# A change to a kernel

A Trainium2 kernel in raw Bass. Each change is traced through the code before it is run; then its result is given, and at the end why.

## The inputs

From the reference program:

~~~python
D_MODEL = 1024
BATCH = 1
SEQ = 512
DEPTH = 1
CHUNK = 64
EPS = 1e-6
A_HEADS = 8
A_KV_HEADS = 2
A_HEAD_DIM = 64
A_GROUP = A_HEADS // A_KV_HEADS
A_WINDOW = 128
A_WINDOW_CHUNKS = A_WINDOW // CHUNK
REL_BUCKETS = 32
REL_MAX_DIST = 128
B_HEADS = 4
B_KEY_DIM = 128
B_VAL_DIM = 128
B_CONV = 4
B_CONV_CH = 2 * B_HEADS * B_KEY_DIM + B_HEADS * B_VAL_DIM
MEM_LEN = 256
X_HEADS = 4
X_HEAD_DIM = 128
N_GROUPS = 4
EXPERTS_PER_GROUP = 8
N_EXPERTS = N_GROUPS * EXPERTS_PER_GROUP
TOP_K_IN_GROUP = 2
D_EXPERT = 256
IN_SIZES = (A_HEADS * A_HEAD_DIM, A_KV_HEADS * A_HEAD_DIM, A_KV_HEADS * A_HEAD_DIM,
            B_HEADS * B_KEY_DIM, B_HEADS * B_KEY_DIM, B_HEADS * B_VAL_DIM, B_HEADS * B_VAL_DIM,
            B_HEADS, B_HEADS, D_MODEL, D_MODEL)
IN_COLS = sum(IN_SIZES)
kernel_name = "hybrid_swa_gdn_hmoe_block"
~~~

The reference program's inputs, by name, type and shape:

~~~text
x: float32 [1, 512, 1024]
mem: float32 [1, 256, 1024]
rel_bias_table: float32 [32, 8]
norm_mix_g: float32 [1, 1024]
w_in: float32 [1, 1024, 4872]
a_sink: float32 [1, 8]
b_conv_w: float32 [1, 4, 1536]
b_A_log: float32 [1, 4]
b_dt_bias: float32 [1, 4]
b_norm_g: float32 [1, 128]
w_up_a: float32 [1, 512, 1024]
w_up_b: float32 [1, 512, 1024]
w_out: float32 [1, 1024, 1024]
norm_x_g: float32 [1, 1024]
norm_mem_g: float32 [1, 1024]
w_cq: float32 [1, 1024, 512]
w_ck: float32 [1, 1024, 512]
w_cv: float32 [1, 1024, 512]
w_co: float32 [1, 512, 1024]
norm_ffn_g: float32 [1, 1024]
w_group_router: float32 [1, 1024, 4]
b_group_router: float32 [1, 4]
w_expert_router: float32 [1, 1024, 32]
b_expert_router: float32 [1, 32]
w_exp_gate: float32 [1, 32, 1024, 256]
w_exp_up: float32 [1, 32, 1024, 256]
w_exp_down: float32 [1, 32, 256, 1024]
norm_final_g: float32 [1024]
~~~

## The kernel

This version passes the check below. Parts that the changes do not touch are left out, as marked.

~~~python
import itertools
from contextlib import ExitStack
import numpy as np
import concourse.bass as bass
from concourse import mybir
F32 = mybir.dt.float32
F32R = mybir.dt.float32r
I32 = mybir.dt.int32
ALU = mybir.AluOpType
ACT = mybir.ActivationFunctionType
AX = mybir.AxisListType.X
P = 128
T = 512
NT = T // P
D = 1024
KD = D // P
EPS = 1e-6
A_HEADS, A_DIM, WIN = 8, 64, 64
A_KEYS = 3 * WIN
BIAS_W = 192
B_HEADS = 4
X_HEADS = 4
MEM = 256
NM = MEM // P
BUCKETS = 32
EXPERTS, GROUPS, PER_GROUP, FE = 32, 4, 8, 256
CAP = 64
ROUNDS = T // CAP
ROUND_SLOTS = CAP * EXPERTS
SLOTS = T * EXPERTS
PAD_DEST = 1 << 20
PAD = 4096
U32 = mybir.dt.uint32
RT_SLOT = KD * 36 + 36
LEVELS = [1, 2, 4, 8, 16, 32, 64]
BANKS = 8
TURN = 32
RING = 3
CHUNK_W = 2048
UNROLL = 6
EW = 2 * KD * FE + 2 * D
TURNS, REST = divmod(EXPERTS, UNROLL)
LAST_EXPERT = EXPERTS - 1
GATES = UNROLL + 1
DEEP = 3
LAG = 4
BIG = 1e30
C_AQ, C_AK, C_BQ, C_BZ, C_AB, C_GA, C_GB = 0, 512, 768, 2304, 2816, 2824, 3848
K_ID, K_INCL, K_STRICT, K_ONES, K_M1T, K_LEVEL = 0, 1, 2, 3, 4, 5
K_COLS = (K_LEVEL + len(LEVELS)) * P
K_IOTA = K_COLS
K_GIOTA = K_IOTA + EXPERTS
K_BUCKET = K_GIOTA + GROUPS
K_SUM = K_BUCKET + BIAS_W
K_SLOT = K_SUM + 8
K_DEST = K_SLOT + CAP
K_HALF = K_DEST + 2 * NT
K_ALL = K_HALF + 1
# ... lines 59 to 87 left out
def pieces_after(job):
    k = job[0]
    if k in ("tA", "tk", "tAT", "tv"):
        return 1
    if k in ("P", "PX") and job[1] % 2:
        return 1 if job[2] < 5 else 2
    if job == ("qk", 3):
        return 1
    return 2 if k in ("u", "S") or job == ("w", 1) else 0
# ... lines 97 to 109 left out
    def chunk_pair(a, b):
        out = []
        for kind in ("G", "kk", "qk", "tA", "tk", "tAT", "tv"):
            out += [(kind, a), (kind, b)]
        for n in range(1, len(LEVELS)):
            out += [("P", a, n), ("P", b, n)]
            for c in (a, b):
                out.append(("PX", c, n))
        out += [("w", c) for c in (a, b) if c]
        for c in (a, b):
            out += [("u", c)] + [("o1", c)] * (c > 0) + [("S", c)] * (c < NT - 1) + [("o2", c)]
        return out
# ... lines 122 to 150 left out
PARTIAL = ("gp", "wp", "g0", "ra", "xw")
LATE_BANKS = {"g0": 0, "gt": 0, "k3": 2, "ls": 5, "most": 4, "kr": 6}
KEPT = ("kr", "k3")
EXP_AT = {("sc", 0, 3): 0, ("sc", 1, 3): 1, ("sc", 3, 0): 2, ("pt", 2, 3): 3}
SOFTMAX_AT = {("gb", 1): 0, ("sc", 2, 0): 1, ("sc", 3, 0): 2, ("gb", 5): 3}
ON_ACT = {"o2", "tAT", "w", "u", "ty", "ga", "gb", "pt", "pv", "aq", "ak", "av", "cq", "xs", "xp"}
COPIED_BY_DVE = (("xp", 2, 0), ("xp", 3, 0))
LAST_TILE = NT - 1
X_POOL = 2
def split(job):
    return job[0] in ("conv", "z", "ak", "aq", "gp", "ga", "gb", "ua", "ub", "wp", "wo", "cq", "co")
def low_in_place(c):
    return c[0] in ("ua", "ub") or c == ("wo", 0) or (c[0] == "w_in" and (c[1] < C_BQ or c[1] >= C_GA))
def emptied_by(job):
    if job == ("g0", NT - 1):
        return "act"
    if job[0] in PARTIAL or job[0] in KEPT:
        return None
    if job in COPIED_BY_DVE:
        return "dve"
    return "act" if job[0] in ON_ACT or job[:2] == ("hT", "ffn") else "dve"
# ... lines 172 to 198 left out
def program(nc, x, mem, rel_bias_table, norm_mix_g, w_in, a_sink, b_conv_w, b_A_log, b_dt_bias, b_norm_g,
# ... lines 200 to 239 left out
    def before_part(m):
        return split_chunks[m - 2] if m >= 2 else None
# ... lines 242 to 262 left out
        held[bank_index[job]] = job
    bias_rows = nc.dram_tensor("bias_rows", (A_HEADS, WIN, BIAS_W), F32, kind="Internal").ap()
    h_rows = nc.dram_tensor("h_rows", (T, D), F32, kind="Internal").ap()
    slot_dest = nc.dram_tensor("slot_dest", (SLOTS, 1), I32, kind="Internal").ap()
    y_half = nc.dram_tensor("y_half", (2 * 2 * T, D // 2), F32, kind="Internal").ap()
    with ExitStack() as ctx:
        def sb(name, shape, dt=F32):
            return ctx.enter_context(nc.sbuf_tensor(name, shape, dt))
        def sem(name):
            return ctx.enter_context(nc.semaphore(name))
        bank = ctx.enter_context(nc.psum_tensor("bank", [P, BANKS, 512], F32))
        xres = sb("xres", [P, NT, D])
        with nc.sbuf_tensor("y_hi", [P, KD, T], F32R) as y_hi:
            pass
        hT = sb("hT", [P, KD, T])
        rows = sb("rows", [P, 2, D])
        with nc.sbuf_tensor("ring_low", [P, RING, CHUNK_W], F32R) as ring_low:
            pass
        ring = sb("ring", [P, RING, CHUNK_W])
        cst = sb("cst", [P, K_SLOT])
        ids = sb("ids", [P, 2 * NT], I32)
        TINY = 984
        tiny = sb("tiny", [P, TINY])
        rt = sb("rt", [P, 1280])
        arena_words = 32768
        with nc.sbuf_tensor("arena", [P, arena_words], F32) as arena:
            pass
        sb("arena_below", [P, arena_words // 2])
        h_hi, h_lo = sb("h_hi", [P, KD, T], F32R), sb("h_lo", [P, KD, T], F32R)
        w_high, w_low = sb("w_high", [P, 2, CHUNK_W], F32R), sb("w_low", [P, 2, CHUNK_W], F32R)
        y_lo = w_low[:, :, :].rearrange("p b (k t) -> p (b k) t", t=T)
        tiny_at = [0]
        def cutter(buf, limit, start=0):
            top = [start] if buf is not tiny else tiny_at
            def cut(words, pattern=None, **kw):
                a = buf[:, top[0]:top[0] + words]
                top[0] += words
                assert top[0] <= limit, top[0]
                return a.rearrange(pattern, **kw) if pattern else a
            return cut
# ... lines 303 to 323 left out
        mem_rows = hT[:, 0:4, :].rearrange("p (m k) t -> p m (k t)", m=NM)
        for home, names in ((xres_flat, ("x", "at", "e", "bgk")),
                            (hT[:, :, :].rearrange("p k t -> p (k t)"), ("xt", "bv", "kd", "aqk"))):
            cut = cutter(home, KD * T)
            for name in names:
                work[name] = cut(2 * T, "p (b h l) -> p b h l", b=2, h=B_HEADS)
# ... lines 330 to 333 left out
        conv_y, conv_th = gate_a[:, 0:2, :], gate_a[:, 2:4, :]
        conv_sq = [gate_a[:, 4, :], gate_a[:, 5, :]] + [aqT[:, n, :] for n in range(4)]
        ss_rows = [akT, av[:, :, :].rearrange("p i t -> p (i t)")]
        memT = arena[:, 10240:12288].rearrange("p (k m) -> p k m", k=KD)
        cqT = arena[:, 12288:14336].rearrange("p (h t) -> p h t", h=X_HEADS)
        ckT = arena[:, 14336:15360].rearrange("p (h m) -> p h m", h=X_HEADS)
        cv = arena[:, 15360:16384].rearrange("p (m c) -> p m c", m=NM)
        hT_flat = hT[:, :, :].rearrange("p k t -> p (k t)")
        x_row = [hT_flat[:, D * t:D * t + D] for t in range(NT)]
        prob = [r.rearrange("p (h m) -> p h m", h=X_HEADS) for r in x_row]
        normed_row = x_row[0:NT - 1] + [rows[:, 1, :]]
        first_rows = rows[:, 0, 512:D]
        first_at = rows[:, 0, 0:NT * CAP].rearrange("p (t s) -> p t s", t=NT)
        x_turned = [r.rearrange("p (k t) -> p k t", k=KD) for r in x_row]
        x_row_parts = y_hi[:, :, :].rearrange("p k t -> p (k t)")
        out_lo = [x_row_parts[:, D * t + 512:D * t + D].rearrange("p (k l) -> p k l", k=4) for t in range(NT)]
        probT = [rows[:, n, :].rearrange("p (h m t) -> p h m t", h=X_HEADS, m=NM) for n in range(2)]
        gain_out = arena[:, arena_words - D:arena_words]
        cut = cutter(hT[:, :, :].rearrange("p k t -> p (k t)"), KD * T)
        rows_flat = rows[:, :, :].rearrange("p t d -> p (t d)")
        spare_row = rows_flat[:, DEEP * 512:DEEP * 512 + 512]
        xg = cut(DEEP * D, "p (b d) -> p b d", b=DEEP)[0:CAP]
        xgT = cut(2 * KD * CAP, "p (b k s) -> p b k s", b=2, k=KD)
        gated = rt[:, 0:P]
        hid = gated
        gate_th = gated
        hidT = rt[:, P:2 * P]
        ysb = rows[:, :, :].rearrange("p t (b n) -> p (t b) n", n=512)[:, 0:DEEP]
        cut = cutter(tiny, TINY)
        cols = cut(4 * KD + 48)
        gcol = {k: cols[:, KD * n:KD * n + KD] for n, k in enumerate(("mix", "x", "mem"))}
# ... lines 365 to 388 left out
        before = cut(160, "p (t e) -> p t e", t=NT + 1)
# ... lines 390 to 408 left out
        def const(k):
            return cst[:, k * P:(k + 1) * P]
        ident = const(K_ID)
        def over_heads(m):
            return m.rearrange("p (o l) -> p o l", o=1).to_broadcast([P, B_HEADS, P])
        def per_head(s, c, n=P):
            return s[:, 4 * c:4 * c + 4].rearrange("p (h o) -> p h o", o=1).to_broadcast([P, B_HEADS, n])
# ... lines 416 to 423 left out
        h_hi_ready = {k: sem("h_hi_" + k) for k in ("mix", "x", "y", "m", "ox")}
# ... lines 425 to 460 left out
        w_loaded = [sem(f"w_loaded{b}") for b in range(UNROLL)]
        down_loaded = [sem(f"down_loaded{b}") for b in range(UNROLL)]
        idx_set, gathering, turning, loading = sem("idx_set"), sem("gathering"), sem("turning"), sem("loading")
# ... lines 464 to 480 left out
            def count(s):
                counted[s.name] = counted.get(s.name, 0) + 1
                return counted[s.name]
            def mark(ins, s=own):
                ins.then_inc(s, 1)
                count(s)
            def after(ins, s=own):
                ins.then_inc(s, 1)
                eng.wait_ge(s, count(s))
            def tell(s):
                eng.sem_inc(s, 1)
                count(s)
            return after, mark, tell, counted
        def job_done(eng, job):
            eng.wait_ge(done, at[job] + 1)
        def job_empty(eng, job):
            eng.wait_ge(emptied[emptied_by(job)], nth[job])
        def chunk(c):
            return ring[:, place[c] % RING, :]
        def chunk_free(eng, c):
            if c in part_of and not low_in_place(c):
                eng.wait_ge(w_lo, part_of[c] + 1)
            else:
                job_done(eng, last_use[c])
        def parts_free(eng, m):
            if before_part(m):
                job_done(eng, last_use[before_part(m)])
        def split_columns(c):
            return slice(0, P) if c == ("w_in", C_AK) else slice(0, 256)
        def high_of_chunk(c):
            return w_high[:, part_of[c] % 2, :]
        def interleaved(c):
            return c[0] == "w_in" and c[1] < C_AK
        def landed(c):
            same = chunks[place[c] % RING:place[c] + 1:RING]
            return 16 * sum(4 if interleaved(one) else 2 for one in same)
        def low_of_chunk(c):
            return ring_low[:, place[c] % RING, :] if low_in_place(c) else w_low[:, part_of[c] % 2, :]
        def by_row(tile):
            return tile.rearrange("p (k c) -> p k c", c=256)
        def bank_of(job):
            return bank[:, bank_index[job], :]
        def columns(tile, n, odd):
            b = LEVELS[n]
            return tile.rearrange("p h (m two b) -> p h m two b", two=2, b=b)[:, :, :, int(odd), :]
        def half_bank(o, n):
            return o[:, 0:B_HEADS * P // 2].rearrange("p (h m b) -> p h m b", h=B_HEADS, b=LEVELS[n])
        def zs_of(job):
            _, n, tp = job
            return zs[:, 2 * tp:2 * tp + 2, 2 * n:2 * n + 2, :].rearrange("p t h d -> p t (h d)")
        def scores_of(t):
            n = A_KEYS if t else P
            return xres_flat[:, A_HEADS * A_KEYS * (t % 2):][:, 0:A_HEADS * n].rearrange("p (h k) -> p h k", h=A_HEADS)
        def per_a_head(t, i, n):
            return stat2[:, t % 2, 8 * i:8 * i + 8].rearrange("p (h o) -> p h o", o=1).to_broadcast([P, A_HEADS, n])
        NORM_TILES = {"mix": 0, "mem": NT, "x": NT + NM}
        LAST_HALF = slice(18, 19)
        HALF = P // 2
        def vector(v):
            return v.rearrange("(k p) -> k p", p=P)
        def everywhere(v, n):
            return v.to_broadcast([P, n])
# ... lines 543 to 561 left out
        FIRST, SMALL, LATE = 16 * len(first), 16 * len(small), 16 * len(late)
        LAST_ORDER = (0, 2, 1, 3)
        LOAD_ORDER = ((0, 0), (2, 0), (0, 1), (2, 1), (1, 0), (3, 0), (1, 1), (3, 1))
        hidT_bank = bank[:, 1, 2 * P:3 * P]
        def y_rows(t, j):
            first = (UNROLL - 2) * EW - 2 * D + (2 * t + j) * D
            return arena[:, first:first + D]
        def sum_banks(t):
            first = (0, 4, 6, 2)[t]
            return bank[:, first:first + 2, :]
        def y_total(b):
            return 16 * len(range(b, LAST_EXPERT, DEEP))
        STORES = [(t, slice(0, D)) for t in LAST_ORDER[:-1]] + [(LAST_ORDER[-1], slice(512 * h, 512 * h + 512)) for h in range(2)]
        MORE = (ROUNDS - 1) * EXPERTS
        def rounds(eng):
            with eng.Fori(1, ROUNDS, 1) as r:
                with eng.Fori(0, EXPERTS, 1) as e:
                    yield r, e, r * EXPERTS + e - EXPERTS
        block = ctx.enter_context(nc.Block())
        def chunk_source(c, lo):
            kind, c0 = c
            if kind == "ua":
                return w_up_a[0, 4 * lo:4 * lo + 256, c0:c0 + 512].rearrange("(k p) c -> p k c", p=HALF)
            if kind == "wo":
                rows_of, columns_of = slice(512 * (c0 % 2), 512 * (c0 % 2) + 512), slice(512 * (c0 // 2), 512 * (c0 // 2) + 512)
                return w_out[0, rows_of, columns_of].rearrange("(k p) c -> p k c", p=P)[lo:lo + HALF]
            w, width = {"w_in": (w_in, 256), "ub": (w_up_b, 512), "ck": (w_ck, 256),
                        "cv": (w_cv, 256), "cq": (w_cq, 256), "co": (w_co, 512)}[kind]
            return w[0, :, c0:c0 + width].rearrange("(k p) c -> p k c", p=P)[lo:lo + HALF]
        def expert_parts(e):
            def home(b):
                return arena[:, b * EW:(b + 1) * EW] if b < UNROLL - 1 else ring[:, :, :].rearrange("p r w -> p (r w)")
            n = e % GATES
            if n < UNROLL:
                gate, up = home(n)[:, 0:KD * FE], home(n)[:, KD * FE:2 * KD * FE]
            else:
                gate, up = arena[:, arena_words - KD * FE:arena_words], xres[:, 2:NT, :].rearrange("p t d -> p (t d)")
            return [gate.rearrange("p (k f) -> p k f", k=KD), up.rearrange("p (k f) -> p k f", k=KD),
                    home(e % UNROLL)[:, 2 * KD * FE:EW].rearrange("p (k n) -> p k n", k=2)]
        def expert_sources(e):
            pick = bass.ds(e, 1) if not isinstance(e, int) else slice(e, e + 1)
            return [w_exp_gate[0, pick].rearrange("o (p k) f -> (o p) k f", k=KD),
                    w_exp_up[0, pick].rearrange("o (p k) f -> (o p) k f", k=KD),
                    w_exp_down[0, pick].rearrange("o (k p) n -> (o p) k n", p=P)]
        @block.sync
        def _(sp):
            for t in range(NT):
                sp.dma_start(xres[:, t, :], x[0, t * P:(t + 1) * P, :]).then_inc(x_in[t], 16)
            def load_part(b, i):
                source = expert_sources(b)[i]
                if b == 0 and i < 2:
                    source = (w_exp_gate, w_exp_up)[i][0, 0].rearrange("(k p) f -> p k f", p=P)
                sp.dma_start(expert_parts(b)[i], source).then_inc(down_loaded[b] if i == 2 else w_loaded[b], 16)
            for n, c in enumerate(chunks):
                if n >= RING:
# ... lines 617 to 638 left out
                if n == place[("ub", 512)]:
                    job_done(sp, ("pt", NT - 1, 3))
                    for t in range(NT):
                        sp.dma_start(xres[:, t, :], x[0, t * P:(t + 1) * P, :]).then_inc(x_in[t], 16)
                if n == place[("cq", 0)]:
                    sp.wait_ge(merged_ready, KD)
                    for i in range(3):
                        load_part(0, i)
                if n == place[("co", 0)]:
                    job_done(sp, ("ck", 1, 1))
                    for i in range(3):
                        load_part(1, i)
            job_done(sp, ("cq", X_HEADS - 1))
            for i in range(3):
                load_part(3, i)
            chunk_free(sp, chunks[-1])
            for i in range(3):
                load_part(UNROLL - 1, i)
            job_done(sp, ("xs", NT - 1, 1))
            load_part(2, 0)
            job_done(sp, ("xv", NT - 1))
            load_part(2, 1)
            job_done(sp, ("co", NT - 1, 1))
            load_part(2, 2)
            sp.wait_ge(hrow_ready, NT)
            for i in range(3):
                load_part(4, i)
            def load_gate(e):
                sp.dma_start(expert_parts(e)[0], expert_sources(e)[0]).then_inc(w_loaded[e % UNROLL], 16)
            def load_up(e):
                sp.dma_start(expert_parts(e)[1], expert_sources(e)[1]).then_inc(w_loaded[e % UNROLL], 16)
            def load_down(e):
                sp.wait_ge(down_done, e + 1 - UNROLL)
                sp.dma_start(expert_parts(e)[2], expert_sources(e)[2]).then_inc(down_loaded[e % UNROLL], 16)
            load_gate(GATES - 1)
            job_done(sp, ("k3", 1))
            load_up(GATES - 1)
            for e in range(GATES, EXPERTS):
                sp.wait_ge(w_loaded[(e - 2) % UNROLL], 32 * ((e - 2) // UNROLL) + 32)
                sp.sem_inc(loading, 1)
                sp.wait_ge(gu_done, e + 1 - GATES)
                load_gate(e)
                load_up(e)
                load_down(e - 1)
            load_down(LAST_EXPERT)
            most = sp.value_load(most_i[0:1, :], min_val=0, max_val=T)
            with sp.If(most > CAP):
                sp.wait_ge(down_done, EXPERTS)
                sp.wait_ge(listed, 16 * 2 * NT)
                for r, e, n in rounds(sp):
                    sp.wait_ge(more_pe, n * 4 + 1)
                    for lo in (0, CAP):
                        sp.dma_start(y_all[lo:lo + CAP, :], slot_dest.rearrange("(s e) o -> s (e o)", e=EXPERTS)[bass.ds(r * CAP, CAP), :]).then_inc(more_idx_in, 16)
                    for part, src in zip(expert_parts(UNROLL - 1), expert_sources(e)):
                        sp.dma_start(part, src).then_inc(more_w, 16)
# ... lines 694 to 706 left out
        def _(pool):
# ... lines 708 to 710 left out
            def low_part(m):
                c = split_chunks[m]
                if not low_in_place(c):
                    parts_free(pool, m)
                pool.wait_ge(chunk_in[place[c] % RING], landed(c))
                pool.wait_ge(w_hi, m + 1)
                for kk in range(0, KD, 2):
                    low, full, high = [by_row(tile)[:, kk:kk + 2, split_columns(c)] for tile in (low_of_chunk(c), chunk(c), high_of_chunk(c).bitcast(F32))]
                    after(pool.tensor_tensor(low, full, high, ALU.subtract), w_lo if kk == KD - 2 else step["pool"])
            def low_of_hT(phase, t):
                pool.wait_ge(h_hi_ready[phase], 2 * t + 2)
                s = (slice(0, P), slice(4, KD), slice(t * P, (t + 1) * P))
                after(pool.tensor_tensor(h_lo[s], hT[s], h_hi[s].bitcast(F32), ALU.subtract), pool_lo_ready[phase])
            def totals(c):
                pool.wait_ge(oh_ready, 2 * c + 2)
                after(pool.tensor_tensor(before[:, c + 1, :], before[:, c, :], oh[2][:, c, :], ALU.add), before_ready)
                for j in range(2):
                    after(pool.tensor_scalar(dest_of[j][:, c, :], oh[j][:, c, :], dest_id[:, j * NT + c:j * NT + c + 1], None, ALU.mult), dest_ready if j else step["pool"])
            lead = chunk(split_chunks[0])
            pool.wait_ge(diag_ready, NT)
            for n in range(4):
                s = slice(n * CHUNK_W // 4, (n + 1) * CHUNK_W // 4)
                pool.wait_ge((lead_hi, w_hi)[n // 2], 1)
                after(pool.tensor_tensor(w_low[:, 0, s], lead[:, s], w_high[:, 0, s].bitcast(F32), ALU.subtract), w_lo if n == 3 else step["pool"])
            for t in range(NT):
                low_of_hT("mix", t)
# ... lines 737 to 814 left out
            def column(table, rows_of, i, b):
                e = i * UNROLL + b
                return table[rows_of, e:e + 1] if isinstance(i, int) else table[rows_of, bass.ds(e, 1)]
            def gather(i, b):
                if not isinstance(i, int) or i * UNROLL + b >= DEEP:
                    pool.wait_ge(turned, i * UNROLL + (b + 1 - DEEP))
                pool.tensor_copy(idx[b][0:CAP, :], column(idx_all, slice(0, CAP), i, b)).then_inc(idx_set, 1)
                pool.wait_ge(idx_set, i * UNROLL + b + 1)
                if isinstance(i, int) and i == 0 and b == 0:
                    return
                pool.sem_inc(gathering, 1)
                pool.indirect_dma_start(out=xg[:, b % DEEP, :], out_offset=None, in_=h_rows,
                                        in_offset=bass.IndirectOffsetOnAxis(ap=idx[b][0:CAP, :], axis=0),
                                        bounds_check=last_row, oob_is_err=False).then_inc(gathered[b], 16)
            def scatter(at_y, y, s):
                pool.indirect_dma_start(out=y_half, out_offset=bass.IndirectOffsetOnAxis(ap=at_y, axis=0),
                                        in_=ysb[:, y, :], in_offset=None, bounds_check=last_half, oob_is_err=False).then_inc(s, 16)
            def put(i, b):
                e1 = i * UNROLL + (b + 1)
                pool.tensor_copy(y_idx[b], column(y_all, slice(0, P), i, b)).then_inc(put_set, 1)
                pool.wait_ge(put_set, e1)
                pool.wait_ge(y_sb, e1 + 2)
                pool.sem_inc(gathering, 1)
                scatter(y_idx[b], b % DEEP, y_out[b % DEEP])
# ... lines 839 to 856 left out
            with pool.If(most > CAP):
# ... lines 858 to 862 left out
                for r, e, n in rounds(pool):
                    pool.wait_ge(more_idx_in, n * 32 + 32)
                    pool.tensor_copy(y_idx[1], y_all[:, bass.ds(e, 1)]).then_inc(more_idx, 1)
                    pool.wait_ge(more_idx, n * 5 + 1)
                    pool.sem_inc(gathering, 1)
                    pool.tensor_scalar(y_idx[0], y_idx[1], 2.0, half_id, ALU.mult, ALU.add).then_inc(more_idx, 1)
                    pool.wait_ge(more_idx, n * 5 + 2)
                    pool.sem_inc(gathering, 1)
                    pool.tensor_scalar(y_idx[0], y_idx[0], -2.0 * PAD, None, ALU.add).then_inc(more_idx, 1)
                    pool.tensor_scalar(idx[1][0:CAP, :], y_idx[1][0:CAP, :], float(T), float(T), ALU.is_ge, ALU.mult).then_inc(more_idx, 1)
                    pool.wait_ge(more_idx, n * 5 + 4)
                    pool.sem_inc(gathering, 1)
                    pool.tensor_tensor(idx[0][0:CAP, :], y_idx[1][0:CAP, :], idx[1][0:CAP, :], ALU.subtract).then_inc(more_idx, 1)
                    pool.wait_ge(more_idx, n * 5 + 5)
                    pool.sem_inc(gathering, 1)
                    pool.indirect_dma_start(out=xg[:, 0, :], out_offset=None, in_=h_rows,
                                            in_offset=bass.IndirectOffsetOnAxis(ap=idx[0][0:CAP, :], axis=0),
                                            bounds_check=last_row, oob_is_err=False).then_inc(more_gathered, 16)
                    pool.wait_ge(more_y, n + 2)
                    pool.sem_inc(gathering, 1)
                    scatter(y_idx[0], 0, more_out)
                    pool.wait_ge(more_out, n * 16 + 16)
            for n in range(2):
                own, two = slice(14 + 2 * n, 16 + 2 * n), slice(2 * n, 2 * n + 2)
                v, y, y2 = var[:, two], rstd[:, own], newton[:, two]
                pool.wait_ge(squared, 17 + 2 * n)
# ... lines 889 to 895 left out
        def _(pe):
            def chunk_here(c):
                pe.wait_ge(chunk_in[place[c] % RING], landed(c))
            def sums(o, pairs):
                for n, (l, r) in enumerate(pairs):
                    ins = pe.matmul(o, l, r, start=(n == 0), stop=(n == len(pairs) - 1))
                return ins
            def split_sums(o, pairs, count=None, place=0):
                count = count or len(pairs)
                for n, ((l_hi, l_lo), (r_hi, r_lo)) in enumerate(pairs, place):
                    pe.matmul(o, l_hi, r_hi, start=(n == 0), stop=False)
                    pe.matmul(o, l_hi, r_lo, start=False, stop=False)
                    ins = pe.matmul(o, l_lo, r_hi, start=False, stop=(n == count - 1))
                return ins
            def w_parts(c, kk, lo, n, k=KD):
                start = kk * (CHUNK_W // k) + lo
                return [part[:, start:start + n] for part in (high_of_chunk(c), low_of_chunk(c))]
            def y_parts(kk):
                return y_hi[:, kk, :], y_lo[:, kk, :]
            def out_parts(kk, t):
                return h_hi[:, kk, t * P:(t + 1) * P], out_lo[t][:, kk, :]
            def h_parts(kk, columns=slice(0, T)):
                return h_hi[:, kk, columns], h_lo[:, kk, columns]
            def wide(c, k=KD):
                return chunk(c).rearrange("p (k c) -> p k c", k=k)
            def emit(job):
                k, o = job[0], bank_of(job)
                oh4 = o.rearrange("p (h l) -> p h l", h=4)
                for c in chunks_of(job) if job != ("z", 0, 0) else []:
                    if split(job):
                        pe.wait_ge(w_hi, part_of[c] + 1)
                        pe.wait_ge(w_lo, part_of[c] + 1)
                    else:
                        chunk_here(c)
                c0 = chunks_of(job)[0] if chunks_of(job) else None
                if k == "vec":
# ... lines 932 to 981 left out
                if job == ("z", 0, 0):
                    pe.wait_ge(w_hi, 1)
                    for t in range(2):
                        to, tok = o[:, 256 * t:256 * t + 256], slice(t * P, (t + 1) * P)
                        pe.wait_ge(h_hi_ready["mix"], 2 * t + 2)
                        for h_of, w_of in ((h_hi, 0), (h_hi, 1), (h_lo, 0)):
                            if h_of is h_lo:
# ... lines 989 to 996 left out
                if k == "z":
                    if job == ("z", 0, 1):
                        pe.wait_ge(h_hi_ready["mix"], 2 * NT)
                        pe.wait_ge(h_lo_ready["mix"], NT)
                        pe.wait_ge(pool_lo_ready["mix"], NT)
# ... lines 1002 to 1127 left out
                if k == "cq":
                    h = job[1]
                    pe.wait_ge(h_hi_ready["x"], 2 * NT)
                    pe.wait_ge(h_lo_ready["x"], 2 * NT - X_POOL)
                    pe.wait_ge(pool_lo_ready["x"], X_POOL)
# ... lines 1133 to 1154 left out
                if k == "co":
                    _, t, n = job
                    job_empty(pe, ("xv", t))
                    pe.wait_ge(h_hi_ready["ox"], t + 1)
                    return split_sums(o, [(out_parts(kk, t), w_parts(c0, kk, 0, 512, 4)) for kk in range(4)])
                if k == "rt":
# ... lines 1161 to 1224 left out
            def turn(b, s):
                pe.sem_inc(turning, 1)
                for kk in range(KD):
                    src = xg[:, b % DEEP, :].rearrange("p (d k) -> p k d", k=KD)[:, kk, :]
                    ins = pe.transpose(bank[:, 0, CAP * kk:CAP * kk + CAP], src, ident[0:CAP, 0:CAP])
                ins.then_inc(s, 1)
            def turn_rows(i, b):
                pe.wait_ge(gathered[b], 16 * i + (16 if b else 0))
                turn(b, turned)
            def gate_up(e, x, s):
                gate, up, _ = expert_parts(e)
                for kk in range(KD):
                    for half in range(2):
                        for n, w in enumerate((gate, up)):
                            ins = pe.matmul(bank[CAP * half:CAP * half + CAP, 1, P * n:P * n + P], xgT[:, x, kk, :],
                                            w[:, kk, P * half:P * half + P], start=(kk == 0 and n == 0), stop=(kk == KD - 1),
                                            skip_group_check=True)
                ins.then_inc(s, 1)
            def down_rows(b, o, s):
                down = expert_parts(b)[2]
                for kk in range(2):
                    for half in range(2):
                        ins = pe.matmul(bank[CAP * half:CAP * half + CAP, o, :], hidT[:, CAP * kk:CAP * kk + CAP],
                                        down[:, kk, 512 * half:512 * half + 512], start=(kk == 0), stop=(kk == 1))
                ins.then_inc(s, 1)
            def expert(i, b, turn_next, turn_last=False):
                e1 = i * UNROLL + b + 1
                pe.wait_ge(w_loaded[b], 32 * i + 32)
                pe.wait_ge(turned_sb, e1)
                gate_up(e1 - 1, b % 2, gu_done)
# ... lines 1255 to 1312 left out
        def _(act):
            after, _, _, _ = steps(act, step["act"])
            def copy(o, i, s, scale=1.0):
                after(nc.scalar.activation(o, i, ACT.Copy, scale=scale), s)
            for dst, src in first:
                act.dma_start(dst, src).then_inc(first_in, 16)
            def high_part(m):
                c = split_chunks[m]
                parts_free(act, m)
                act.wait_ge(chunk_in[place[c] % RING], landed(c))
                copy(*(by_row(tile)[:, :, split_columns(c)] for tile in (high_of_chunk(c), chunk(c))), w_hi)
            def high_of_hT(phase, t):
                if phase == "x":
                    job_done(act, ("wo", 1, t))
                for q in range(2):
                    job_empty(act, ("hT", phase, t, q))
                    copy(h_hi[:, 4 * q:4 * q + 4, t * P:(t + 1) * P], hT[:, 4 * q:4 * q + 4, t * P:(t + 1) * P], h_hi_ready[phase])
# ... lines 1330 to 1348 left out
            def x_square(t):
                n = NORM_TILES["x"] + t
                job_empty(act, ("wo", 1, t))
                after(nc.scalar.activation(rows[:, t % 2, :], xres[:, t, :], ACT.Square, accum_out=squares[:, n:n + 1]), squared)
            norm_rows("mix", NT, lambda t: xres[:, t, :])
            for n, job in enumerate(jobs):
# ... lines 1355 to 1427 left out
                if k == "pt":
                    g = c
                    if g < 2:
                        copy(pt_own[:, 4 * g:4 * g + 4, :], oh4, e)
                    else:
                        copy(pt_prev[HALF:P, 4 * (g - 2):4 * (g - 2) + 4, :], oh4[HALF:P], e)
                if k == "pv":
                    copy(yaT[:, :, c * P:(c + 1) * P], oh4, e)
                if k == "G":
                    act.wait_ge(diff_ready, c + 1)
                    after(nc.scalar.activation(work["e"][:, c % 2], work["e"][:, c % 2], ACT.Exp), dec_exp)
                if k == "tAT":
                    copy(work["at"][:, c % 2], oh4, e)
                if k == "w":
                    copy(work["w"][:, c % 2], oh4, e, scale=-1.0)
                if k == "u":
                    copy(u_sb[:, :, :], oh4, e)
                if k == "ty":
                    copy(ybT[:, :, c * P:(c + 1) * P], oh4, e)
                if job in (("gb", 6), ("cv", 0)):
                    n, y, need = (0, yaT, ("pv", NT - 1)) if k == "cv" else (1, ybT, ("ty", NT - 1))
                    job_empty(act, need)
                    if n == 0:
                        job_done(act, ("hT", "mem", NM - 1, 1))
                    copy(y_hi[:, 4 * n:4 * n + 4, :], y, h_hi_ready["y"])
                if k == "ua":
                    act.wait_ge(merged_ready, c + 1)
                    copy(h_hi[:, c, :], gate_a[:, c, :], h_hi_ready["m"])
                if job == ("gb", 5):
                    act.wait_ge(mem_in, 16)
# ... lines 1458 to 1465 left out
                if k == "cq":
                    copy(cqT[:, c, :], o, e, scale=float(P) ** -0.5)
                if k == "xs":
                    _, t, hp = job
                    act.wait_ge(xmax_ready, xmax_count[job])
                    if t == 0 and hp == 0:
                        act.wait_ge(h_lo_ready["x"], 2 * NT - X_POOL)
                        act.wait_ge(pool_lo_ready["x"], X_POOL)
                    for i in range(2):
                        h, so = 2 * hp + i, 16 * t
                        n = NORM_TILES["x"] + t
                        ins = nc.scalar.activation(prob[t][:, h, :], o[:, MEM * i:MEM * i + MEM], ACT.Exp, bias=xstat[:, so + 4 + h:so + 5 + h],
                                                   scale=rstd[:, n:n + 1], accum_out=xstat[:, so + 8 + h:so + 9 + h])
                        after(ins, e if i else step["act"])
                if k == "xp" and mine:
                    if job[1] >= 2:
                        job_done(act, ("xv", job[1] - 2))
                    copy(probT[job[1] % 2][:, 2 * c:2 * c + 2, :, :].rearrange("p h m t -> p (h m) t"), oh4, e)
                if k == "xv":
                    job_done(act, job)
                    copy(h_hi[:, 0:4, c * P:(c + 1) * P], oh4, h_hi_ready["ox"])
                if k == "co" and job[1] == LAST_TILE:
                    _, t, q = job
                    job_empty(act, job)
                    job_done(act, ("xv", t))
                    s = slice(512 * q, 512 * q + 512)
                    after(nc.scalar.activation(normed_row[t][:, s], xres[:, t, s], ACT.Square, accum_out=squares[:, 10 + t:11 + t] if q else squares[:, LAST_HALF]), squared)
                elif k == "co" and c == 1:
                    t = job[1]
                    job_empty(act, job)
                    after(nc.scalar.activation(normed_row[t], xres[:, t, :], ACT.Square, accum_out=squares[:, 10 + t:11 + t]), squared)
                if job[:2] == ("hT", "ffn"):
                    _, _, t, q = job
                    copy(x_turned[t][:, 4 * q:4 * q + 4, :], oh4, e)
                    if (t, q) == (LAST_TILE, 1):
                        act.wait_ge(ffn_rstd, NT)
                        copy(normed_row[t], xres[:, t, :], hrow_ready, scale=rstd[:, 10 + t:11 + t])
                        act.dma_start(h_rows[t * P:(t + 1) * P, :], normed_row[t]).then_inc(last_hrow_out, 16)
                if k == "rt" and c < NT - 1:
                    act.wait_ge(ffn_rstd, c + 1)
                    job_done(act, job)
                    copy(x_row[c], xres[:, c, :], hrow_ready, scale=rstd[:, 10 + c:11 + c])
                if job == ("g0", NT - 1):
                    copy(first_rows, o, e)
                if k == "most":
                    act.wait_ge(grp_ready, 1)
                    after(nc.scalar.activation(g1[:, :, :], g1[:, :, :], ACT.Exp), grp_exp)
                    act.wait_ge(grp_ready, 2)
                    after(nc.scalar.activation(r4, r4, ACT.Exp), grp_exp)
            act.sem_inc(y_sb, 2)
            def act_experts(i, count):
                for b in range(count):
                    e1, y = i * UNROLL + b + 1, b % DEEP
                    act.wait_ge(gu_done, e1)
                    nc.scalar.activation(gate_th, bank[:, 1, 0:P], ACT.Tanh, scale=0.5).then_inc(gth_ready, 1)
                    act.wait_ge(down_done, e1)
                    if not isinstance(i, int) or i * UNROLL + b >= DEEP:
                        act.wait_ge(y_out[y], i * (16 * UNROLL // DEEP) + 16 * (b // DEEP))
                    nc.scalar.activation(ysb[:, y, :], bank[:, 4 + b % 2, :], ACT.Copy).then_inc(y_sb, 1)
                    if isinstance(i, int) and i * UNROLL + b == LAST_EXPERT - 1:
                        act.wait_ge(own_turned, 1)
                        nc.scalar.activation(own_token, bank[:, 0, :].rearrange("p (t l) -> p t l", t=NT), ACT.Copy).then_inc(own_token_ready, 1)
# ... lines 1528 to 1534 left out
            most = act.value_load(most_i[0:1, :], min_val=0, max_val=T)
            with act.If(most > CAP):
                act.sem_inc(more_y, 1)
                for b in range(DEEP):
                    act.wait_ge(y_out[b], y_total(b))
# ... lines 1540 to 1552 left out
        def _(dve):
# ... lines 1554 to 1556 left out
            def rsqrt(o, v, n, s=None):
                tmp = newton[:, 0:n]
                after(ts(o.bitcast(I32), v.bitcast(I32), 1, None, ALU.arith_shift_right))
                after(ts(o.bitcast(I32), o.bitcast(I32), -1.0, 1597463007.0, ALU.mult, ALU.add))
                for i in range(3):
                    after(tt(tmp, o, o, ALU.mult))
                    after(stt(out=tmp, in0=tmp, scalar=-0.5, in1=v, op0=ALU.mult, op1=ALU.mult))
                    after(stt(out=o, in0=tmp, scalar=1.5, in1=o, op0=ALU.add, op1=ALU.mult), (s if i == 2 else None) or step["dve"])
            def rms(base, n, s=None):
                dve.wait_ge(squared, base + n)
                after(ts(var[:, 0:n], squares[:, base:base + n], 1.0 / D, EPS, ALU.mult, ALU.add))
                rsqrt(rstd[:, base:base + n], var[:, 0:n], n, s)
# ... lines 1569 to 1577 left out
            def turned_by_gains(x, gains=gain_slots):
                return tt(xgT[:, x, :, :], bank[:, 0, :].rearrange("p (k s) -> p k s", k=KD), gains, ALU.mult)
            def tap(i, s):
                n = 3 * KD + 12 * (3 - s) + i
                return cols[:, n:n + 1]
            def silu(i):
                dve.wait_ge(th_ready, i + 1)
                after(stt(out=qkv[:, i, :], in0=conv_th[:, i % 2, :], scalar=1.0, in1=conv_y[:, i % 2, :], op0=ALU.add, op1=ALU.mult), silu_ready)
            def low_of_hT(phase, t):
                dve.wait_ge(h_hi_ready[phase], 2 * t + 1)
                s = (slice(0, P), slice(0, 4), slice(t * P, (t + 1) * P))
                after(tt(h_lo[s], hT[s], h_hi[s].bitcast(F32), ALU.subtract), h_lo_ready[phase])
                if phase == "x" and t >= X_POOL:
                    dve.wait_ge(h_hi_ready[phase], 2 * t + 2)
                    s = (slice(0, P), slice(4, KD), slice(t * P, (t + 1) * P))
                    after(tt(h_lo[s], hT[s], h_hi[s].bitcast(F32), ALU.subtract), h_lo_ready[phase])
            def choose_experts(c):
                after(nc.vector.max(top_e[:, c, :], l_e[:, c, :]))
                after(nc.vector.max_index(top_ei, top_e[:, c, :], l_e[:, c, :]))
                after(nc.vector.tensor_copy(sel_e[:, c, :], top_ei[:, 0:2]))
                iota = cst[:, K_IOTA:K_IOTA + EXPERTS]
                after(ts(oh[0][:, c, :], iota, sel_e[:, c, 0:1], None, ALU.is_equal))
                after(stt(out=oh[2][:, c, :], in0=iota, scalar=sel_e[:, c, 1:2], in1=oh[0][:, c, :], op0=ALU.is_equal, op1=ALU.add), oh_ready)
                after(ts(oh[1][:, c, :], iota, sel_e[:, c, 1:2], None, ALU.is_equal), oh_ready)
            for job in jobs:
# ... lines 1603 to 1743 left out
                if k in ("P", "PX"):
# ... lines 1745 to 1750 left out
                    elif width == HALF:
                        w = columns(xt, job[2], True)[0:HALF]
                        after(tt(w, w, half_bank(o, job[2])[0:HALF], ALU.subtract), e)
                    else:
                        w = columns(xt, job[2], True)
                        after(tt(w, w, half_bank(o, job[2]), ALU.subtract))
                        if width < TURN:
                            after(nc.vector.transpose(x.rearrange("p h l -> p (h l)"), xt.rearrange("p h l -> p (h l)")), e)
                        else:
                            for lo in (0, HALF):
                                even, odd = slice(lo, lo + TURN), slice(lo + TURN, lo + HALF)
                                after(nc.vector.transpose(x[odd, :, even], xt[even, :, odd]), e if lo else step["dve"])
                if k == "o1":
# ... lines 1764 to 1778 left out
                if k in ("ua", "ub"):
# ... lines 1780 to 1782 left out
                    if k == "ua":
# ... lines 1784 to 1786 left out
                        for kk in [c - 1] * (c > 0) + [c] * (c == KD - 1):
                            dve.wait_ge(h_hi_ready["m"], kk + 1)
                            after(tt(h_lo[:, kk, :], gate_a[:, kk, :], h_hi[:, kk, :].bitcast(F32), ALU.subtract), h_lo_ready["m"])
                if k == "wo":
                    _, n, t = job
                    if n == 0:
                        dve.wait_ge(x_in[t], 32)
                    xs = xres[:, t, 512 * n:512 * n + 512]
                    after(stt(out=xs, in0=o, scalar=0.5, in1=xs, op0=ALU.mult, op1=ALU.add), e)
                if job in (("gb", 6), ("cv", 0)):
                    n, y = (0, yaT) if k == "cv" else (1, ybT)
                    dve.wait_ge(h_hi_ready["y"], 2 - n)
                    after(tt(y_lo[:, 4 * n:4 * n + 4, :], y, y_hi[:, 4 * n:4 * n + 4, :].bitcast(F32), ALU.subtract), h_lo_ready["y"])
                if job in COPIED_BY_DVE:
                    job_done(dve, ("xw", job[1] - 2))
                    after(nc.vector.tensor_copy(probT[job[1] % 2][:, 0:2, :, :].rearrange("p h m t -> p (h m) t"), oh4), e)
                if k == "xv":
                    dve.wait_ge(h_hi_ready["ox"], c + 1)
                    s = (slice(0, P), slice(0, 4), slice(c * P, (c + 1) * P))
                    after(tt(out_lo[c], oh4, h_hi[s].bitcast(F32), ALU.subtract), e)
                if k == "cv":
                    after(nc.vector.tensor_copy(cv[:, :, 256 * c:256 * c + 256], o.rearrange("p (m c) -> p m c", m=NM)), e)
                if k == "ck":
                    after(nc.vector.tensor_copy(ckT[:, 2 * job[1] + c, :], o[:, 0:MEM]), e)
                if job == ("cv", 0):
                    dve.wait_ge(late_in, LATE)
                    after(tt(w_rt[:, :, :], w_rt[:, :, :], gcol["ffn"].rearrange("p (k o) -> p k o", o=1).to_broadcast([P, KD, 36]), ALU.mult), w_rt_ready)
                if k == "gb" and c == 5:
                    rms(NORM_TILES["mem"], NM, rstd_ready)
                if k == "xs":
                    _, t, hp = job
                    job_done(dve, job)
                    least, n = xstat[:, 16 * t + 4 + 2 * hp:16 * t + 6 + 2 * hp], NORM_TILES["x"] + t
                    after(nc.vector.tensor_reduce(least, o.rearrange("p (h m) -> p h m", h=2), AX, ALU.max, negate=True))
                    after(ts(least, least, rstd[:, n:n + 1], None, ALU.mult), xmax_ready)
# ... lines 1822 to 1831 left out
                if k == "rt":
# ... lines 1833 to 1842 left out
                    after(nc.vector.tensor_copy(sel_g, top_gi[:, 0:1]))
                    after(ts(pen, cst[:, K_GIOTA:K_GIOTA + GROUPS], sel_g, 1.0, ALU.is_equal, ALU.subtract))
                    le = l_e[:, c, :].rearrange("p (g i) -> p g i", g=GROUPS)
                    after(stt(out=le, in0=pen.rearrange("p (g o) -> p g o", o=1).to_broadcast([P, GROUPS, PER_GROUP]), scalar=BIG, in1=le, op0=ALU.mult, op1=ALU.add))
# ... lines 1847 to 1882 left out
            def own_slots():
                gains = lambda j: own_gain[j].rearrange("p (t o) -> p t o", o=1).to_broadcast([P, NT, CAP])
                twice = lambda one: one.rearrange("p t (o s) -> p t o s", o=1).to_broadcast([P, NT, 2, CAP])
                for j in range(2):
                    tt(own_gain[j].rearrange("p (t o) -> p t o", o=1), oh[j][:, :, LAST_EXPERT:EXPERTS], wgt[j].rearrange("p (t o) -> p t o", o=1), ALU.mult).then_inc(own_made, 1)
                for j in range(2):
                    dve.wait_ge(own_made, j + 1)
                    tt(at_slot[j], at_slot[j], gains(j), ALU.mult).then_inc(own_made, 1)
                dve.wait_ge(own_made, 4)
                tt(own_slot, twice(at_slot[0]), twice(at_slot[1]), ALU.add).then_inc(own_made, 1)
# ... lines 1893 to 1923 left out
            def add_own(t):
                dve.wait_ge(own_summed, t + 1)
                halves = xres[:, t, :].rearrange("p (h c) -> p h c", h=2)
                after(tt(halves, halves, sum_banks(t), ALU.add))
            def add(t):
                for j in range(2):
                    dve.wait_ge(y_in[t][j], 16)
                    ins = stt(out=xres[:, t, :], in0=y_rows(t, j), scalar=wgt[j][:, t:t + 1], in1=xres[:, t, :], op0=ALU.mult, op1=ALU.add)
                    after(ins, res_ready if j else step["dve"])
            def finish(place):
                t = LAST_ORDER[place]
                dve.wait_ge(root_ready, place // 2 + 1)
                halves = lambda tile: tile.rearrange("p (h c) -> p h c", h=2)
                source = sum_banks(t) if t >= 2 else halves(xres[:, t, :])
                for h in (slice(0, 2),) if place < NT - 1 else (slice(0, 1), slice(1, 2)):
                    after(stt(out=halves(xres[:, t, :])[:, h], in0=source[:, h], scalar=rstd[:, 14 + place:15 + place], in1=halves(gain_out)[:, h], op0=ALU.mult, op1=ALU.mult), fin_ready)
# ... lines 1940 to 1949 left out
_INS = ['x', 'mem', 'rel_bias_table', 'norm_mix_g', 'w_in', 'a_sink', 'b_conv_w', 'b_A_log', 'b_dt_bias', 'b_norm_g', 'w_up_a', 'w_up_b', 'w_out', 'norm_x_g', 'norm_mem_g', 'w_cq', 'w_ck', 'w_cv', 'w_co', 'norm_ffn_g', 'w_group_router', 'b_group_router', 'w_expert_router', 'b_expert_router', 'w_exp_gate', 'w_exp_up', 'w_exp_down', 'norm_final_g']
def kernel(**inputs):
# ... lines 1952 to 1957 left out
    for name, a in named:
        arrays[f"in_{name}"] = a
        args.append(nc.dram_tensor(f"in_{name}", a.shape, mybir.dt.from_np(a.dtype), kind="ExternalInput").ap())
    args.append(nc.dram_tensor("result", (1, T, D), F32, kind="ExternalOutput").ap())
# ... lines 1962 to 1965 left out
~~~

## The check

Each version is built for the chip and then run in the instruction-level simulator with its race detector on. The run must end, and the outputs must be finite and agree with the reference within bounds. A version can fail by a data race, a semaphore race, a deadlock, NaN or inf, wrong values, a read of memory that it has not written, or a refusal by the build. The simulator fills memory that was never written with NaN and refuses most reads of bytes that still belong to an earlier tile.

## Change 1, to the kernel above

~~~diff
--- before.py
+++ after.py
@@ -674,8 +674,6 @@
             job_done(sp, ("k3", 1))
             load_up(GATES - 1)
             for e in range(GATES, EXPERTS):
-                sp.wait_ge(w_loaded[(e - 2) % UNROLL], 32 * ((e - 2) // UNROLL) + 32)
-                sp.sem_inc(loading, 1)
                 sp.wait_ge(gu_done, e + 1 - GATES)
                 load_gate(e)
                 load_up(e)
~~~

### Trace

1. The diff has one hunk, in the SP loop `for e in range(GATES, EXPERTS)`. It drops `sp.wait_ge(w_loaded[(e - 2) % UNROLL], 32 * ((e - 2) // UNROLL) + 32)` and `sp.sem_inc(loading, 1)`. The gu_done wait, load_gate, load_up and load_down stay. Touched: the order of SP's reloads, semaphores w_loaded[0..5], and semaphore loading.

2. Does anything need `loading`? The printed lines create it and increment it once per trip, 25 trips for e = 7..31. No printed line waits on it. gathering and turning are likewise only incremented in print. Parts of the kernel are left out, so the absence of a reader is not fully shown, but no printed wait loses its producer.

3. Can the gate and up bytes be overwritten too early? expert_parts uses `n = e % GATES` with GATES = 7. Load 7 reuses the slot of expert 0 and waits gu_done >= 1. Load 19 reuses expert 12's slot and waits gu_done >= 13. Load 31 reuses expert 24's slot and waits gu_done >= 25. The increment is on the last matmul of gate_up, after the reads. The data reuse remains ordered, closed by `sp.wait_ge(gu_done, e + 1 - GATES)`.

4. Can the down bytes or their semaphore go wrong? load_down(e - 1) waits down_done >= e - 6. At e = 19 it loads down 18 after experts 0..12 have finished, and down 12 was the previous user of both home(0) and down_loaded[0]. Space and semaphore both repeat every 6, so this wait covers both.

5. Does the same hold for w_loaded? load_gate and load_up each add 16 to `w_loaded[e % UNROLL]`, period 6, while their buffers have period 7. PE waits `w_loaded[b] >= 32 * i + 32` before gate_up. For e = 19, b = 1 and i = 3; the previous user of w_loaded[1] is expert 13. The remaining wait gives gu_done >= 13, meaning experts 0..12. Expert 13 is exactly the one left out.

6. What covered expert 13 before? At e = 15 SP waited for w_loaded[1] >= 32 * 2 + 32 = 96, both transfers of expert 13. Only after that could e = 19 start. In general load e was behind the proof that e - 6 had landed, made at trip e - 4. The first trips, e = 7..10, have no such direct proof for experts 1..4. At e = 7 the old wait proved expert 5, issued after expert 1 on the same queue; at e = 8 it proved expert 6, issued after expert 2. The direct argument begins at e = 11, where expert 5 was proved at e = 7. This leaves some doubt about how strictly the detector judges queue order.

7. Follow e = 19 after the change. Before expert 13, w_loaded[1] holds 64 from experts 1 and 7. PE needs 96 for expert 13, with gate 13 and up 13 adding 32. SP may pass gu_done >= 13 while up 13 is unfinished and issue gate 19 and up 19 on the same semaphore. Then 64 + gate 13 + gate 19 = 96 meets the wait without up 13. Partial increments of 1 from separate engines can mix too.

8. Does queue order rule that out? All four transfers are issued from SP. The Trainium skill's DMA page states that completion is not FIFO per issuing engine and that two in-flight DMAs sharing a semaphore can fill each other's count. Its advice is one semaphore per in-flight slot. Seven slots with six semaphores break that once the landed wait is gone. The last trip is alike: load 31 shares w_loaded[1] with expert 25, while gu_done >= 25 covers only 0..24.

9. Could another retained wait repair it? The preceding load_down(e - 2) waits down_done >= e - 7, weaker than needed: at e = 19 it covers experts 0..11. No SP wait on w_loaded remains in the printed loop. The expert tensors are 1 MiB per transfer, so several loads queued together are plausible.

10. Could it hang? Dropping a wait cannot withhold gu_done or down_done, and increment totals of w_loaded are unchanged. No deadlock appears in print. NaN is unlikely, since the slots hold earlier weights.

11. Forecast: the ambiguous w_loaded wait from step 7 comes first, with a read of still-landing weights as its consequence. The remaining possibility of a pass rests on the detector accepting SP queue order or observed landing.

Verdict before the run: it fails with a semaphore race (chance of passing: 27 in 100).

### Result

The version failed with a semaphore race.

~~~text
SemaphoreRace: PE (I-4837) waits for semaphore $190 w_loaded2 >= 32, which can be met by SP (I-202) (incremented it to 16), SP (I-204) (incremented it to 32) and also by SP (I-220) (incremented it to 48), SP (I-221) (incremented it to 64): on hardware the wait may pass after either.
~~~

## Trying a fix

Steps 5 and 7 found it, here one turn earlier: I-202 and I-204 are expert 2's gate and up, I-220 and I-221 expert 8's, all on `w_loaded2`. Trip 8's `gu_done >= 2` excludes expert 2. The reload must follow PE's wait for expert e - 6, hence `gu_done >= e - 5`.

~~~diff
--- before.py
+++ after.py
@@ -675,5 +675,5 @@
             load_up(GATES - 1)
             for e in range(GATES, EXPERTS):
-                sp.wait_ge(gu_done, e + 1 - GATES)
+                sp.wait_ge(gu_done, e + 1 - UNROLL)
                 load_gate(e)
                 load_up(e)
~~~

At trip 8 the wait becomes `gu_done >= 3`, which PE reaches only after passing expert 2's wait on `w_loaded2`; every later reuse is ordered alike, up to trip 31 with 26. The seven buffers stay protected. Expert e - 6 needs gate, up and down transfers issued in earlier trips, so no cycle appears in print. The remaining risk is left-out code that relied on the removed landing wait. Chance of passing: 90 in 100.

The patched version passed the check.

The run confirms that `gu_done >= e - 5` is enough for the checker; the patched version was not run on a chip. It cures the fault: PE has passed expert e - 6's wait before the shared semaphore rises again. It gives up the seventh gate and up slot's extra expert of lead. Trip 8 is not "one turn earlier" than trip 19 but 11 trips. Nor must the reload follow PE's wait: it is also safe when it follows the landing of expert e - 6's gate and up, so the patch orders more than the fault requires.

## Why change 1 failed

The deciding rule is in both the message and the Trainium skill's DMA page: a wait on a count is sound only if no later transfer on that semaphore can fill it. Before the change, from e = 11 on, the wait made at trip e - 4 proved directly that expert e - 6 had landed. For e = 7 to 10 protection ran through the landing of later SP loads, a chain the checker accepts; it was not run on a chip.

The trace in hindsight. The forecast was right. Step 5 decided it, and its recounts and those of steps 6 and 7 hold. One reason is too wide: step 10 says that the slots hold earlier weights, which for expert weights is true only from expert 7 on. Experts 0 to 6 are the first experts in their gate and up slots, and expert 2's lie over arena words that held `cqT`, `ckT` and `cv`.

The trace followed experts 13 and 19, while the fault showed at an earlier trip. Step 6 did note that e = 8 relied on expert 6. The result settles the doubt of step 11: without the wait the checker does not accept SP issue order alone. The pass of the patched version agrees with step 5: one more expert in the `gu_done` wait was what was lacking. Step 2 rested partly on left-out lines. The patched version keeps `loading` without increments in this loop and passes, so no left-out wait needed them.

To carry over. When a wait is dropped from a loop of DMA loads whose buffers rotate with one period and whose semaphores with another, check that a remaining wait proves the semaphore's previous user has landed, starting at the first trips.
